# A change to a kernel

A Trainium2 kernel in Tile. Each change is traced through the code before it is run; then its result is given, and at the end why.

## The inputs

From the reference program:

~~~python
D_MODEL = 2048
BATCH = 1
SEQ = 256
DEPTH = 2
S5_WIDTH = D_MODEL // 2
S5_GROUP = 16
S5_GROUPS = S5_WIDTH // S5_GROUP
S5_STATE = 64
RET_WIDTH = D_MODEL // 2
RET_HEADS = 4
RET_HEAD_DIM = RET_WIDTH // RET_HEADS
RET_CHUNK = 128
RET_ROPE_THETA = 10000.0
EVEN_IN_WIDTH = S5_WIDTH + 4 * RET_WIDTH
ATT_HEADS = 16
ATT_KV_HEADS = 4
ATT_HEAD_DIM = D_MODEL // ATT_HEADS
ATT_GROUP = ATT_HEADS // ATT_KV_HEADS
ATT_WINDOW = 128
ATT_BLOCK = 128
ROPE_THETA = 500000.0
ROPE_DIM = ATT_HEAD_DIM // 4
ODD_IN_WIDTH = (ATT_HEADS + 2 * ATT_KV_HEADS) * ATT_HEAD_DIM
D_FF = 4 * D_MODEL
N_EVEN = (DEPTH + 1) // 2
N_ODD = DEPTH // 2
DEEPNORM_ALPHA = (2 * DEPTH) ** 0.25
DEEPNORM_BETA = (8 * DEPTH) ** -0.25
LN_EPS = 1e-5
HEAD_NORM_EPS = 1e-6
NEG_INF = -1e30
kernel_name = 'hybrid_s5_retention_swa_encoder'
F32 = jnp.float32
~~~

The reference program's inputs, by name, type and shape:

~~~text
x: float32 [1, 256, 2048]
ln_g: float32 [2, 2, 2048]
ln_b: float32 [2, 2, 2048]
mlp_w1: float32 [2, 2048, 8192]
mlp_w2: float32 [2, 8192, 2048]
even_w_in: float32 [1, 2048, 5120]
even_w_out: float32 [1, 2048, 2048]
s5_lambda_re: float32 [1, 2, 64, 64]
s5_lambda_im: float32 [1, 2, 64, 64]
s5_log_step: float32 [1, 2, 64]
s5_b_re: float32 [1, 2, 64, 64, 16]
s5_b_im: float32 [1, 2, 64, 64, 16]
s5_c_re: float32 [1, 2, 64, 16, 64]
s5_c_im: float32 [1, 2, 64, 16, 64]
s5_d: float32 [1, 64, 16]
s5_w_glu: float32 [1, 1024, 1024]
s5_b_glu: float32 [1, 1024]
ret_log_decay: float32 [1, 2, 4]
odd_w_in: float32 [1, 2048, 3072]
odd_w_out: float32 [1, 2048, 2048]
attn_sink: float32 [1, 16]
~~~

## The kernel

This version passes the check below. Parts that the changes do not touch are left out, as marked.

~~~python
import math
from contextlib import ExitStack
import numpy as np
import concourse.bass as bass
import concourse.bacc as bacc
import concourse.tile as tile
from concourse import mybir
from concourse.bass_utils import run_bass_kernel_spmd
F32 = mybir.dt.float32
F32R = mybir.dt.float32r
I32 = mybir.dt.int32
AF = mybir.ActivationFunctionType
ALU = mybir.AluOpType
AX = mybir.AxisListType
PSUM = bass.MemoryType.PSUM
DRAM = bass.MemoryType.DRAM
D = 2048
L = 256
FF = 8192
ALPHA = float(4.0 ** 0.25)
NG = FF // 1024
C_ID = 0
C_RC = 128
C_RS = C_RC + 256
C_DF = C_RS + 256
C_OC = C_DF + 512
C_OS = C_OC + 32
C_BAND = C_OS + 32
C_D16 = C_BAND + 512
C_END = C_D16 + 16
MAGIC = 12582912.0
LOG2E = 1.4426950408889634
LN2_HI = 0.693359375
LN2_LO = -2.12194440e-4
PI2_1 = 6.28125
PI2_2 = 0.0019350051879882812
PI2_3 = 2.0 * math.pi - PI2_1 - PI2_2
INV_2PI = 0.15915494309189535
def unit(d, q):
    return q // 4 * 32 + d * 16 + q % 4 * 4
class Trunk:
    def __init__(self, tc, I, out):
        self.tc = tc
        self.nc = tc.nc
        self.I = I
        self.out = out
    def ps(self):
        return self.pp.tile([128, 512], F32, name="ps", tag="ps")
    def tt(self, o, a, b, op):
        self.nc.vector.tensor_tensor(o, a, b, op=op)
    def mul(self, o, a, b):
        self.tt(o, a, b, ALU.mult)
    def add(self, o, a, b):
        self.tt(o, a, b, ALU.add)
    def sub(self, o, a, b):
        self.tt(o, a, b, ALU.subtract)
    def ts(self, o, a, s1, op0, s2=None, op1=None):
        if s2 is None:
            self.nc.vector.tensor_scalar(o, a, s1, None, op0=op0)
        else:
            self.nc.vector.tensor_scalar(o, a, s1, s2, op0=op0, op1=op1)
    def stt(self, o, a, s, b, op0, op1):
        self.nc.vector.scalar_tensor_tensor(o, a, s, b, op0=op0, op1=op1)
    def split(self, hi, lo, src):
        self.nc.scalar.copy(hi, src)
        self.sub(lo, src, hi.bitcast(F32))
    def rsqrt(self, out, v, eps, w):
        ve = self.sm.tile([128, w], F32, name="rs_ve", tag="rs_ve")
        self.ts(ve, v, eps, ALU.add)
        self.nc.gpsimd.tensor_tensor(out, ve, self.mhalf[:, 0:w], op=ALU.pow)
    def load(self, dst, src):
        with self.tc.issue_after(self.last):
            self.nc.sync.dma_start(dst, src)
    def weight_order(self):
        r4, r2 = range(4), range(2)
        o = [("even_w_in", n, kc) for n in (0, 1, 2, 4, 6, 8, 3, 5, 7, 9) for kc in r4]
        o += [("even_w_out", n, kc) for a in (0, 2) for kc in (2, 3) for n in (a, a + 1)]
        o += [("w_glu", n, kc) for n in r2 for kc in r2]
        o += [("even_w_out", n, kc) for n in r4 for kc in r2]
        for l in r2:
            if l == 1:
                o += [("odd_w_in", n, kc) for n in (4, 5, 0, 1, 2, 3) for kc in r4]
                o += [("odd_w_out", *x) for x in self.ODD_OUT] + [("odd_w_out", 3, kc) for kc in r4]
            for g in range(NG + 1):
                if g < NG:
                    o += [("mlp_w1", l, n, kc) for n in (2 * g, 2 * g + 1) for kc in r4]
                if g > 0:
                    o += [("mlp_w2", l, 2 * g - 2 + kc, n) for n in r4 for kc in r2]
        return o
    OA, B0, B1, B2 = 3, 16, 22, 32
    LG, KL, LB, AH, LP = 4, 3, 3, 3, 5
    S4, AS, AT, AO = 6, 0, 6, 8
    IN0, SCAN, OUT0 = 7, 9, 17
    TD, VD, KN, LM, LO, SY, LY, BB = 3, 6, 7, 9, 16, 18, 21, 14
    ODD_OUT = [(0, 0), (0, 1), (0, 2), (1, 0), (1, 1), (1, 2), (0, 3), (1, 3), (2, 0), (2, 1), (2, 2), (2, 3)]
    def weights(self, name, *idx):
        while len(self.wready) <= self.ahead and self.wnext < len(self.worder):
            nm, *ix = self.worder[self.wnext]
            self.wnext += 1
            src = self.I[nm]
            for i in ix:
                src = src[i]
            self.wready.append(((nm, *ix), self.wload(src)))
        key, (ws, self.after) = self.wready.pop(0)
        assert key == (name, *idx), (key, name, idx)
        return ws
    def wload(self, src):
        nc = self.nc
        raw = self.wp.tile([128, 4, 512], F32, name="wraw", tag="wraw")
        self.last = nc.sync.dma_start(raw, src).ins
        res = []
        for b in range(2):
            pool = self.wpools[self.wcount % len(self.wpools)]
            self.wcount += 1
            hi = pool.tile([128, 2, 512], F32R, name="whi", tag="whi")
            lo = pool.tile([128, 2, 512], F32R, name="wlo", tag="wlo")
            src = raw[:, 2 * b:2 * b + 2, :]
            c = nc.scalar.copy(hi, src).ins
            d = nc.vector.tensor_tensor(lo, src, hi.bitcast(F32), op=ALU.subtract).ins
            res += [(hi[:, 0, :], lo[:, 0, :]), (hi[:, 1, :], lo[:, 1, :])]
        return res, (c, d)
    def mm3(self, o, a, b, first, last):
        nc = self.nc
        (ah, al), (bh, bl) = a, b
        nc.tensor.matmul(o, lhsT=ah, rhs=bh, start=first, stop=False)
        nc.tensor.matmul(o, lhsT=ah, rhs=bl, start=False, stop=False)
        nc.tensor.matmul(o, lhsT=al, rhs=bh, start=False, stop=last)
    def at(self, tick, phase, fn):
        self.plan.setdefault((tick, phase), []).append(fn)
    def run_phase(self, phase):
        with ExitStack() as st:
            for k in range(2):
                if self.OA >> k & 1 and self.after:
                    st.enter_context(self.tc.issue_after(self.after[k]))
            for fn in self.plan.pop((self.t, phase), ()):
                fn()
    def pre(self):
        self.t += 1
        self.run_phase(0)
    def mid(self):
        self.run_phase(1)
    def post(self):
        self.run_phase(2)
    def gemm_n(self, lhs, seq, nk, wsrc, evac):
        pss, done = {}, {}
        for n, kc in seq:
            ws = self.weights(*wsrc(n, kc))
            self.pre()
            if n not in pss:
                pss[n], done[n] = [self.ps(), self.ps()], 0
            for kk in range(4):
                if kk == 2:
                    self.mid()
                for m in range(2):
                    self.mm3(pss[n][m], lhs(kc * 4 + kk, m), ws[kk],
                             done[n] == 0 and kk == 0, done[n] == nk - 1 and kk == 3)
            done[n] += 1
            self.post()
            if done[n] == nk:
                for m in range(2):
                    evac(n, m, pss[n][m])
    def gemm_ms(self, lhs, ns, nk, wsrc, evac):
        ws = {}
        for m in range(2):
            for n in ns:
                ps = self.ps()
                for kc in range(nk):
                    if m == 0:
                        ws[n, kc] = self.weights(*wsrc(n, kc))
                    self.pre()
                    for kk in range(4):
                        if kk == 2:
                            self.mid()
                        self.mm3(ps, lhs(kc * 4 + kk, m), ws[n, kc][kk],
                                 kc == 0 and kk == 0, kc == nk - 1 and kk == 3)
                    self.post()
                evac(n, m, ps)
    def gemm_t(self, rhs, n, nk, wsrc, evac):
        nc = self.nc
        pss = [self.ps().rearrange("p (a b) -> p a b", a=2) for _ in range(2)]
        for kc in range(nk):
            ws = self.weights(*wsrc(n, kc))
            self.pre()
            for kk in range(4):
# ... lines 185 to 189 left out
                for f in range(4):
                    c = slice(f * 128, f * 128 + 128)
                    o = pss[f // 2][:, f % 2, :]
                    nc.tensor.matmul(o, lhsT=wh[:, c], rhs=xh, start=(k == 0 and f % 2 == 0), stop=False)
                    nc.tensor.matmul(o, lhsT=wh[:, c], rhs=xl, start=False, stop=False)
                    nc.tensor.matmul(o, lhsT=wl[:, c], rhs=xh, start=False,
                                     stop=(k == 4 * nk - 1 and f % 2 == 1))
            self.post()
        for t in range(2):
            evac(n, t, pss[t])
    def new_xT(self):
        self.xh = [self.gp.tile([128, 8, 256], F32R, name="xh", tag="s8") for _ in range(2)]
        self.xl = [self.gp.tile([128, 8, 256], F32R, name="xl", tag="s8") for _ in range(2)]
    def xT_chunk(self, src, m, c):
        ps = self.ps()
        for j in range(4):
            self.nc.tensor.transpose(ps[:, j * 128:(j + 1) * 128], src[:, j * 128:(j + 1) * 128], self.ident)
        ps = ps.rearrange("p (a b) -> p a b", a=4)
        k0 = (c % 2) * 4
        t = slice(m * 128, m * 128 + 128)
        self.split(self.xh[c // 2][:, k0:k0 + 4, t], self.xl[c // 2][:, k0:k0 + 4, t], ps)
    def x_lhs(self, k, m):
        t = slice(m * 128, m * 128 + 128)
        return self.xh[k // 8][:, k % 8, t], self.xl[k // 8][:, k % 8, t]
    def x_rhs(self, k):
        return self.xh[k // 8][:, k % 8, :], self.xl[k // 8][:, k % 8, :]
    def ln_params(self, pool, tags, l, i, final=False):
        def rows():
            self.lng = pool.tile([128, D], F32, name="lng", tag=tags[0])
            self.load(self.lng, self.I["ln_g"][l, i].partition_broadcast(128))
            self.lnb = pool.tile([128, D], F32, name="lnb", tag=tags[1])
            self.load(self.lnb, self.I["ln_b"][l, i].partition_broadcast(128))
        self.ln_rows = rows
        if final:
            rows()
            return
        self.lnT = self.sm.tile([128, 2, 16], F32, name="lnT", tag="lnT")
        self.load(self.lnT, self.I["ln_T"][l, i])
    def ln_stats(self, m, c):
        if c == 0:
            self.st[m] = self.sm.tile([128, 4, 6], F32, name="st", tag="st")
        self.nc.vector.bn_stats(self.st[m][:, c, :], self.acc[:, m, c * 512:(c + 1) * 512])
    def ln_chunk(self, m, c, mv, rstd):
        nc = self.nc
        ps = self.ps()
        for j in range(4):
            k = c * 4 + j
            nc.tensor.transpose(ps[:, j * 128:(j + 1) * 128], self.acc[:, m, k * 128:(k + 1) * 128], self.ident)
        v = self.scr[0].tile([128, 4, 128], F32, name="lnv", tag=self.scr[1])
        for j in range(4):
# ... lines 240 to 245 left out
    def ln_gain(self, m, c):
        cs = slice(c * 512, (c + 1) * 512)
        a = self.acc[:, m, cs]
        self.mul(a, a, self.lng[:, cs])
        self.add(a, a, self.lnb[:, cs])
    def ln_apply(self, m, final=False, later=0):
        nc = self.nc
        mv = self.sm.tile([128, 2], F32, name="mv", tag="mv")
        nc.vector.bn_aggr(mv, self.st[m].rearrange("p a b -> p (a b)"))
        rstd = self.sm.tile([128, 1], F32, name="rstd", tag="rstd")
# ... lines 256 to 270 left out
    def evac_acc(self, m, n, ps, alpha):
        a = self.acc[:, m, n * 512:(n + 1) * 512]
        if alpha:
            self.stt(a, a, ALPHA, ps, ALU.mult, ALU.add)
        else:
            self.add(a, ps, a)
    def mlp(self, l, hp, final):
        nc = self.nc
        def up(g):
            hh = hp.tile([128, 8, 256], F32R, name="hh", tag="hh")
            hl = hp.tile([128, 8, 256], F32R, name="hl", tag="hl")
            def sq(ps):
                r = hp.tile([128, 512], F32, name="r", tag="r")
                s = hp.tile([128, 512], F32, name="s", tag="s")
                nc.scalar.activation(r, ps, AF.Relu)
                nc.gpsimd.tensor_tensor(s, r, r, op=ALU.mult)
                return s
            def evac_t(n, t, ps):
                s = sq(ps.rearrange("p a b -> p (a b)")).rearrange("p (a b) -> p a b", a=2)
                f = (n % 2) * 4 + t * 2
                self.split(hh[:, f:f + 2, :], hl[:, f:f + 2, :], s)
            def evac_n(n, m, ps):
                s = sq(ps)
                def tr():
                    pt = self.ps()
                    for i in range(4):
                        nc.tensor.transpose(pt[:, i * 128:(i + 1) * 128], s[:, i * 128:(i + 1) * 128], self.ident)
                    t = slice(m * 128, m * 128 + 128)
                    self.split(hh[:, 0:4, t], hl[:, 0:4, t], pt.rearrange("p (a b) -> p a b", a=4))
                self.at(self.t + 2, 0, tr)
# ... lines 301 to 310 left out
            def lhs(k, m):
                t = slice(m * 128, m * 128 + 128)
                return hh[:, k, t], hl[:, k, t]
            def evac(n, m, ps):
                self.evac_acc(m, n, ps, g == 0)
                if last:
                    self.ln_stats(m, n)
                    if n == 3:
                        self.ln_apply(m, final, self.LG)
# ... lines 320 to 325 left out
        for g in range(NG):
            H = up(g)
# ... lines 328 to 334 left out
    def s5_tmp(self, nm):
        i = ("ex_x", "ex_n", "ex_r", "ex_q", "ex_s", "step", "y", "em1", "mag", "th").index(nm)
        if self.tmps[i // 4] is None:
            self.tmps[i // 4] = self.ep.tile([128, 4, 64], F32, name="tmps", tag="s1")
        return self.tmps[i // 4][:, i % 4, :]
    def s5_expm1(self, x, out_e=None, out_m1=None):
        t = self.s5_tmp
        xc, n, r, q, s = t("ex_x"), t("ex_n"), t("ex_r"), t("ex_q"), t("ex_s")
        self.ts(xc, x, -88.1, ALU.max, 88.7, ALU.min)
        self.ts(n, xc, LOG2E, ALU.mult, MAGIC, ALU.add)
        self.ts(n, n, MAGIC, ALU.subtract)
# ... lines 346 to 357 left out
    def cmul(self, o, x, y, t):
        (o_r, o_i), (x_r, x_i), (y_r, y_i) = o, x, y
        self.mul(t[0], x_r, y_r)
        self.mul(t[1], x_i, y_i)
        self.sub(o_r, t[0], t[1])
        self.mul(t[0], x_r, y_i)
        self.mul(t[1], x_i, y_r)
        self.add(o_i, t[0], t[1])
    def s5_params(self):
        nc = self.nc
        ep = self.ep
        t = self.s5_tmp
        lam = ep.tile([128, 3, 64], F32, name="lam", tag="s1")
# ... lines 371 to 402 left out
        self.pw = ep.tile([128, 3, 9, 64], F32, name="pw", tag="pw")
# ... lines 404 to 406 left out
        self.add(pw[:, 0, 1, :], mag, cm1)
        nc.vector.tensor_copy(pw[:, 1, 1, :], sn)
        yield
        nr, ni = em1, sn
        self.add(nr, em1, cm1)
        den, t1, t2 = t("ex_r"), t("ex_x"), t("ex_n")
        self.mul(t1, lr, lr)
        self.mul(t2, li, li)
        self.add(den, t1, t2)
        nc.vector.reciprocal(den, den)
        self.z = ep.tile([128, 2, 64], F32, name="z", tag="s1")
        self.mul(t1, nr, lr)
        self.mul(t2, ni, li)
        self.add(t1, t1, t2)
        self.mul(self.z[:, 0, :], t1, den)
        self.mul(t1, ni, lr)
        self.mul(t2, nr, li)
        self.sub(t1, t1, t2)
        self.mul(self.z[:, 1, :], t1, den)
        yield
        for base, lo, cnt in ((1, 2, 1), (2, 3, 2), (4, 5, 4)):
            tt = [ep.tile([128, cnt, 64], F32, name=f"pwt{i}", tag="s1") for i in range(2)]
            o = tuple(pw[:, r, lo:lo + cnt, :] for r in range(2))
            x = tuple(pw[:, r, 1:1 + cnt, :] for r in range(2))
            b = tuple(pw[:, r, base, :].unsqueeze(1).to_broadcast([128, cnt, 64]) for r in range(2))
            self.cmul(o, x, b, tt)
        self.a8 = ep.tile([128, 2, 2, 64], F32, name="a8", tag="a8")
        nc.scalar.copy(self.a8[:, 0, 0, :], pw[:, 0, 8, :])
        nc.scalar.copy(self.a8[:, 1, 1, :], pw[:, 0, 8, :])
        nc.scalar.copy(self.a8[:, 0, 1, :], pw[:, 1, 8, :])
        nc.scalar.mul(self.a8[:, 1, 0, :], pw[:, 1, 8, :], -1.0)
        self.add(pw[:, 2], pw[:, 0], pw[:, 1])
        self.sub(pw[:, 1], pw[:, 1], pw[:, 0])
        yield
    def s5_bbar(self):
        b = self.b_in
        self.bb = bb = self.gp.tile([128, 2, 64, 16], F32, name="bb", tag="s8")
        for h in range(4):
            cs = slice(16 * h, 16 * h + 16)
            tt = [self.ep.tile([128, 16, 16], F32, name=f"bbt{i}", tag="s2") for i in range(2)]
            z = tuple(self.z[:, r, cs].unsqueeze(2).to_broadcast([128, 16, 16]) for r in range(2))
            self.cmul((bb[:, 0, cs], bb[:, 1, cs]), (b[:, 0, cs], b[:, 1, cs]), z, tt)
            yield
    def s5_pow(self, r, c0, k0, rev):
        a = self.pw[:, r, k0:k0 + 8, c0:c0 + 4]
        if rev:
            a = a[:, ::-1, :]
        return a.rearrange("p k q -> p q k").unsqueeze(3).to_broadcast([128, 4, 8, 16])
    def s5_prod(self, o, x, c0, k0, rev, conj):
        ep = self.ep
        sm = self.sm.tile([128, 4, 16], F32, name="xs", tag="xs", bufs=1)
        self.add(sm, x[:, 0], x[:, 1])
        t = [ep.tile([128, 4, 8, 16], F32, name=f"xt{i}", tag="s2") for i in range(2)]
        xb = [a.unsqueeze(2).to_broadcast([128, 4, 8, 16]) for a in (x[:, 0], x[:, 1], sm)]
        re, dif, tot = (self.s5_pow(r, c0, k0, rev) for r in range(3))
        f = lambda a: a.rearrange("p a b c -> p (a b c)")
        o0, o1 = (o[:, r].rearrange("p a b -> p (a b)") for r in range(2))
        k1 = o[:, 1].rearrange("p q (s c) -> p q s c", s=8)
        self.mul(k1, re, xb[2])
        self.mul(t[0], tot, xb[1])
        self.sub(o0, o1, f(t[0]))
        self.mul(t[1], dif, xb[0])
        if conj:
            self.stt(o1, o1, -1.0, f(t[1]), ALU.mult, ALU.subtract)
        else:
            self.add(o1, o1, f(t[1]))
    def s5_in(self, d, q, tick, vtick):
        nc, ep = self.nc, self.ep
        c0 = unit(d, q)
        st = {}
        def make():
            st["F"] = Fm = ep.tile([128, 2, 4, 128], F32, name="Fm", tag="s4")
            self.s5_prod(Fm, self.bb[:, :, c0:c0 + 4], c0, 1, d == 0, False)
        def trans():
            st["T"] = FT = ep.tile([128, 8, 128], F32, name="FT", tag="s4")
            for r in range(2):
                ps = self.ps()
                for i in range(4):
                    nc.tensor.transpose(ps[:, i * 128:(i + 1) * 128], st["F"][:, r, i, :], self.ident)
                nc.scalar.copy(FT[:, r * 4:r * 4 + 4, :], ps.rearrange("p (a b) -> p a b", a=4))
        def state():
            V = self.ps()
            for r in range(2):
                for i in range(4):
                    g = (q * 4 + i) * 2
                    j = r * 4 + i
                    nc.tensor.matmul(V[:, j * 64:(j + 1) * 64], lhsT=st["T"][:, j, :],
                                     rhs=self.U[:, g:g + 2, :].rearrange("p a b -> p (a b)"), start=True, stop=True)
            V = V.rearrange("p (r i g j) -> p r i g j", r=2, i=4, g=2)
            for h in range(2):
                src = V[h * 64:(h + 1) * 64, :, :, h, :]
                if d == 1:
                    src = src[:, :, :, ::-1]
                nc.scalar.copy(self.G[h * 64:(h + 1) * 64, :, c0:c0 + 4, :], src)
        self.at(tick, 0, make)
        self.at(tick + self.TD // 3, self.TD % 3, trans)
        self.at(tick + self.VD // 3, self.VD % 3, state)
    def s5_scan(self, half, j0, j1):
        ep = self.ep
        ps = slice(32 * half, 32 * half + 32)
        a8 = self.a8[:, :, :, ps]
        G = self.G[:, :, ps, :]
        for j in range(j0, j1):
            t = ep.tile([128, 2, 2, 32], F32, name="sc1", tag="sc1")
            p = G[:, :, :, j - 1].unsqueeze(2).to_broadcast([128, 2, 2, 32])
            self.mul(t, p, a8)
            for x in range(2):
                self.add(G[:, :, :, j], G[:, :, :, j], t[:, x])
    def s5_out(self, q, tick):
        nc, ep = self.nc, self.ep
        st = {"E": [None, None], "c": [None, None]}
        def load_c(d):
            st["c"][d] = c = ep.tile([128, 2, 4, 16], F32, name="c", tag="s1")
            self.load(c, self.I["s5_c"][:, :, unit(d, q):unit(d, q) + 4])
        def make(d):
            c0 = unit(d, q)
            st["E"][d] = Em = ep.tile([128, 2, 4, 128], F32, name="Em", tag="s4")
            self.s5_prod(Em, st["c"][d], c0, 0, d == 1, True)
        def stage(d):
            c0 = unit(d, q)
            S = self.stg[d]
            for h in range(2):
                hs = slice(h * 64, (h + 1) * 64)
                kb = (0 if d == 0 else 64) + 16 * h
                nc.scalar.copy(S[hs, :, :, kb:kb + 16], self.bb[hs, :, c0:c0 + 4])
                yb = (32 if d == 0 else 0) + 32 * h
                if d == 0:
                    nc.scalar.copy(S[hs, :, :, yb + 1:yb + 32], self.G[hs, :, c0:c0 + 4, 0:31])
                else:
                    nc.scalar.copy(S[hs, :, :, yb:yb + 31], self.G[hs, :, c0:c0 + 4, 30::-1])
        def mm(d):
            if d == 0:
                st["YK"] = self.ps()
            YK, S = st["YK"], self.stg[d]
            for i in range(4):
                for r in range(2):
                    w = 128 if d == 0 and r == 0 else 96
                    nc.tensor.matmul(YK[:, i * 128 + 32 * d:i * 128 + 32 * d + w],
                                     lhsT=st["E"][d][:, r, i, :], rhs=S[:, r, i, 0:w],
                                     start=(d == 0 and i == 0 and r == 0),
                                     stop=(d == 1 and i == 3 and r == 1))
            if d == 1:
                YK = YK.rearrange("p (i x) -> p i x", i=4)
                st["KT"] = KT = ep.tile([128, 2, 4, 32], F32, name="KT", tag="s1")
                for e in range(2):
                    nc.scalar.copy(KT[:, e], YK[:, :, 96 * e:96 * e + 32])
                st["y1"] = y1 = ep.tile([128, 4, 64], F32, name="y1", tag="s1")
                nc.scalar.copy(y1, YK[:, :, 32:96])
        def kern():
            kt = self.ps()
            for d in range(2):
                nc.tensor.transpose(kt[:, d * 128:(d + 1) * 128],
                                    st["KT"][:, d].rearrange("p a b -> p (a b)"), self.ident)
            kc = ep.tile([128, 240], F32, name="kc", tag="s1")
            nc.scalar.copy(kc[:, 0:128], kt[:, 128:256])
            nc.scalar.copy(kc[:, 128:240], kt[:, 16:128])
            mid = kc[:, 112:128]
            self.add(mid, kt[:, 0:16], mid)
            self.stt(mid, self.d16, self.s5d[:, q:q + 1], mid, ALU.mult, ALU.add)
            st["kd"] = kd = self.dp.tile([128, 240], F32, name="kd", tag="kd", bufs=3)
            nc.gpsimd.dma_start(kd, kc)
        def load_m():
            st["M"] = Mt = ep.tile([128, 8, 128], F32, name="Mt", tag="s4")
            kv = st["kd"].rearrange("(g c) x -> c g x", g=8)
            for s in range(8):
                nc.gpsimd.dma_start(Mt[16 * s:16 * s + 16], kv[:, :, (7 - s) * 16:(7 - s) * 16 + 128])
        def local():
            yl = self.ps()
            for g in range(8):
                nc.tensor.matmul(yl[:, g * 32:(g + 1) * 32], lhsT=st["M"][:, g, :], rhs=self.U[:, q * 8 + g, :],
                                 start=True, stop=True)
            yv = ep.tile([128, 256], F32, name="yv", tag="s1")
            self.add(yv, yl[:, 0:256], st["y1"].rearrange("p a b -> p (a b)"))
            nc.scalar.activation(yv, yv, AF.Gelu_apprx_tanh)
            st["yv"] = yv
        def store_y():
            yv = st["yv"]
            st["yd"] = yd = self.dp.tile([128, 256], F32, name="yd", tag="yd", bufs=3)
            ydv = yd.rearrange("(g c) (t j) -> t c g j", g=8, t=8)
            for t in range(8):
                nc.sync.dma_start(ydv[t], yv[16 * t:16 * t + 16].rearrange("p (g j) -> p g j", g=8))
        def load_y():
            if q == 0:
                self.yg = self.gp.tile([128, 8, 256], F32, name="yg", tag="s8")
            nc.gpsimd.dma_start(self.yg[:, q, :], st["yd"])
        for d in range(2):
            self.at(tick + d - 1, 0, lambda d=d: load_c(d))
            self.at(tick + d, 0, lambda d=d: (make(d), stage(d)))
            self.at(tick + d, 2, lambda d=d: mm(d))
        for d, fn in ((self.KN, kern), (self.LM, load_m), (self.LO, local), (self.SY, store_y), (self.LY, load_y)):
            self.at(tick + d // 3, d % 3, fn)
    def s5_load_u(self, half):
        nc = self.nc
        if half == 0:
            self.U = self.gp.tile([128, 64, 32], F32, name="U", tag="s8")
        uv = self.u_dr[half].rearrange("(g c) (s j) -> s c g j", c=16, s=8)
        for s in range(8):
            nc.sync.dma_start(self.U[16 * s:16 * s + 16, 32 * half:32 * half + 32, :], uv[s])
    def s5_plan(self, t0):
        nc, ep = self.nc, self.ep
        def start():
            self.G = self.gp.tile([128, 2, 64, 32], F32, name="G", tag="s16")
            self.stg = []
            for d in range(2):
                S = ep.tile([128, 2, 4, 128 - 32 * d], F32, name=f"stg{d}", tag=f"stg{d}")
                nc.gpsimd.memset(S, 0.0)
                self.stg.append(S)
        self.at(t0, 0, start)
        i = 0
        for half in range(2):
            for d in range(2):
                for q in range(4 * half, 4 * half + 4):
                    self.s5_in(d, q, t0 + i, t0 + i + 1)
                    i += 1
        for half in range(2):
            a = t0 + 8 * half + self.SCAN
            for k in range(8):
                self.at(a + k, 0, lambda half=half, k=k: self.s5_scan(half, max(1, 4 * k), 4 * k + 4))
        e0 = t0 + self.OUT0
        for q in range(8):
            self.s5_out(q, e0 + 2 * q)
    def glu_in(self, c):
        if c == 0:
            self.yh = self.gp.tile([128, 8, 256], F32R, name="yh", tag="s8")
            self.yl = self.gp.tile([128, 8, 256], F32R, name="yl", tag="s8")
        cs = slice(2 * c, 2 * c + 2)
        self.split(self.yh[:, cs, :], self.yl[:, cs, :], self.yg[:, cs, :])
    def glu(self):
        nc, ep, gp = self.nc, self.ep, self.gp
        self.sh = gp.tile([128, 8, 256], F32R, name="sh", tag="s8")
        self.sl = gp.tile([128, 8, 256], F32R, name="sl", tag="s8")
        def evac(n, t, ps):
            f = n * 4 + t * 2
            sg = ep.tile([128, 2, 256], F32, name="sg", tag="s2")
            p = ep.tile([128, 2, 256], F32, name="sp", tag="s2")
            for i in range(2):
                nc.scalar.activation(sg[:, i, :], ps[:, i, :], AF.Sigmoid, bias=self.bglu[:, f + i:f + i + 1])
                self.mul(p[:, i, :].rearrange("p (j t) -> p t j", t=8),
                         sg[:, i, :].rearrange("p (t j) -> p t j", t=8),
                         self.yg[:, f + i, :].rearrange("p (t j) -> p t j", t=8))
            self.split(self.sh[:, f:f + 2, :], self.sl[:, f:f + 2, :], p)
        for n in range(2):
            self.gemm_t(lambda k: (self.yh[:, k, :], self.yl[:, k, :]), n, 2,
                        lambda n, kc: ("w_glu", n, kc), evac)
    def ret_rot(self, ps, m, dst, scale):
        nc, ep = self.nc, self.ep
        v = lambda a: a.rearrange("p (h x d) -> p h x d", h=2, x=2)
        cos = self.rc[:, 0, m, :].unsqueeze(1).to_broadcast([128, 4, 128])
        sin = self.rc[:, 1, m, :].unsqueeze(1).to_broadcast([128, 4, 128])
        t1 = ep.tile([128, 512], F32, name="rt1", tag="s2")
        t2 = ep.tile([128, 512], F32, name="rt2", tag="s2")
        w = lambda a: a.rearrange("p (x d) -> p x d", x=4)
        self.mul(w(t1), w(ps), cos)
        self.mul(w(t2), w(ps), sin)
        o = ep.tile([128, 512], F32, name="ro", tag="s2")
        self.sub(v(o)[:, :, 0, :], v(t1)[:, :, 0, :], v(t2)[:, :, 1, :])
        self.add(v(o)[:, :, 1, :], v(t1)[:, :, 1, :], v(t2)[:, :, 0, :])
        def tr():
            pt = self.ps()
            for i in range(4):
                nc.tensor.transpose(pt[:, i * 128:(i + 1) * 128], o[:, i * 128:(i + 1) * 128], self.ident)
            nc.scalar.mul(dst[:, :, m * 128:(m + 1) * 128], pt.rearrange("p (a b) -> p a b", a=4), scale)
        self.at(self.t + 1, 1 + m, tr)
    def ret_scores(self, hp, h, st):
        nc, ep = self.nc, self.ep
        hd = hp * 2 + h
        qT, kT = st["q"], st["k"]
        dt = ep.tile([128, 512], F32, name="dt", tag="s2")
        d2 = ep.tile([128, 512], F32, name="d2", tag="s2")
        nc.scalar.activation(dt, self.diff, AF.Relu, scale=self.lneg[:, hd:hd + 1])
        nc.scalar.activation(d2, self.diff, AF.Relu, scale=self.lg[:, 4 + hd:5 + hd])
        self.add(dt, dt, d2)
        nc.scalar.activation(dt, dt, AF.Exp, scale=-1.0)
        ps = self.ps().rearrange("p (a b) -> p a b", a=2)
        for jt in range(2):
            for x in range(2):
                nc.tensor.matmul(ps[:, jt, :], lhsT=kT[:, 2 * h + x, jt * 128:(jt + 1) * 128],
                                 rhs=qT[:, 2 * h + x, :], start=(x == 0), stop=(x == 1))
        st["P", h] = P = ep.tile([128, 2, 256], F32, name="P", tag="s2")
        self.mul(P, ps, dt.rearrange("p (a b) -> p a b", a=2))
    def ret_out(self, h, st):
        nc = self.nc
        P, v, gt, rt = st["P", h], st["v"], st["g"], st["r"]
        o = self.ps().rearrange("p (a b) -> p a b", a=2)
        for m in range(2):
            for jt in range(2):
                nc.tensor.matmul(o[:, m, :], lhsT=P[:, jt, m * 128:(m + 1) * 128],
                                 rhs=v[:, jt, h * 256:(h + 1) * 256], start=(jt == 0), stop=(jt == 1))
        mv = self.sm.tile([128, 2, 2], F32, name="hmv", tag="hmv")
        for m in range(2):
            s6 = self.sm.tile([128, 6], F32, name="hst", tag="hst")
            nc.vector.bn_stats(s6, o[:, m, :])
            nc.vector.bn_aggr(mv[:, m, :], s6)
        rstd = self.sm.tile([128, 2], F32, name="hrstd", tag="hrstd")
        self.rsqrt(rstd, mv[:, :, 1], 1e-6, 2)
        for m in range(2):
            r = rt[:, m, h * 256:(h + 1) * 256]
            self.stt(r, o[:, m, :], mv[:, m, 0:1], gt[:, m, h * 256:(h + 1) * 256], ALU.subtract, ALU.mult)
            self.ts(r, r, rstd[:, m:m + 1], ALU.mult)
    def ret_T(self, m, st):
        ps = self.ps()
        for i in range(4):
            self.nc.tensor.transpose(ps[:, i * 128:(i + 1) * 128], st["r"][:, m, i * 128:(i + 1) * 128], self.ident)
        t = slice(m * 128, m * 128 + 128)
        self.split(st["T"][:, 0, :, t], st["T"][:, 1, :, t], ps.rearrange("p (a b) -> p a b", a=4))
    def even(self):
        nc, I, at = self.nc, self.I, self.at
        with ExitStack() as st:
            ep = self.ep = Slab(st.enter_context(self.tc.tile_pool(name="even", bufs=1)),
                                {"s4": 9, "s2": 7, "s1": 8, "sc1": 2})
            dp = self.dp = st.enter_context(self.tc.tile_pool(name="evdram", bufs=1, space=DRAM))
            self.tmps = [None] * 3
# ... lines 719 to 722 left out
            def load_x(c):
                xs[c] = x = ep.tile([128, 2, 512], F32, name="x0", tag="s4")
                self.last = nc.sync.dma_start(
                    x, I["x"][:, c * 512:(c + 1) * 512].rearrange("(m p) f -> p m f", m=2)).ins
            def trans_x(c):
                for m in range(2):
                    self.xT_chunk(xs[c][:, m, :], m, c)
            def load_small():
                for nm, sz, src in (("s5d", 8, I["s5_d"]), ("bglu", 8, I["b_glu"]),
# ... lines 732 to 735 left out
                    small[nm] = ep.tile([128, sz], F32, name=nm, tag=nm)
# ... lines 737 to 739 left out
                lneg = ep.tile([128, 8], F32, name="lneg", tag="lneg")
# ... lines 741 to 752 left out
            def load_b():
                self.b_in = self.gp.tile([128, 2, 64, 16], F32, name="b", tag="s8")
                self.load(self.b_in, I["s5_b"])
            at(self.LB, 0, load_b)
            at(3, 0, load_small)
            bbar = self.s5_bbar()
            at(self.BB // 3, self.BB % 3, lambda: [None for _ in par])
            for h in range(4):
                d = (self.B0, self.B1, self.B2, self.B2 + 12)[h]
                at(d // 3, d % 3, lambda: next(bbar))
            self.u_dr = [dp.tile([512, 256], F32, name=f"u_dr{i}", tag=f"u_dr{i}") for i in range(2)]
            def evac_u(n, t, ps):
                u = ep.tile([128, 2, 8, 32], F32, name="u", tag="s2")
                for i in range(2):
                    nc.scalar.copy(u[:, i], ps[:, i, :].rearrange("p (j s) -> p s j", s=8))
                nc.gpsimd.dma_start(self.u_dr[n][t * 256:t * 256 + 256].rearrange("(i p) x -> p i x", i=2),
                                   u.rearrange("p i s j -> p i (s j)"))
            for half in range(2):
                at(4 + 4 * half, 0, lambda half=half: self.s5_load_u(half))
            self.s5_plan(self.IN0)
            for n in range(2):
                self.gemm_t(self.x_rhs, n, 4, lambda n, kc: ("even_w_in", n, kc), evac_u)
            rs = []
            for hp in range(2):
                R = {}
                rs.append(R)
                R["q"] = ep.tile([128, 4, 256], F32, name="qT", tag="s4")
                R["k"] = ep.tile([128, 4, 256], F32, name="kT", tag="s4")
                R["v"] = ep.tile([128, 2, 512], F32, name="v", tag="s4")
                R["g"] = ep.tile([128, 2, 512], F32, name="gt", tag="s4")
                evs = [lambda n, m, ps, R=R: self.ret_rot(ps, m, R["q"], 1.0),
                       lambda n, m, ps, R=R: self.ret_rot(ps, m, R["k"], 1.0 / 16.0),
                       lambda n, m, ps, R=R: nc.scalar.copy(R["v"][:, m, :], ps),
                       lambda n, m, ps, R=R: nc.scalar.activation(R["g"][:, m, :], ps, AF.Silu)]
                t = 8 + 16 * hp
                def alloc(R=R):
                    R["r"] = ep.tile([128, 2, 512], F32, name="rt", tag="s4")
                    R["T"] = self.gp.tile([128, 2, 4, 256], F32R, name="rr", tag="s8")
# ... lines 791 to 800 left out
            def load_xr():
                for m in range(2):
                    x = self.gp.tile([128, D], F32, name="xr", tag="s8")
                    self.load(x, I["x"][m * 128:(m + 1) * 128, :])
                    xr.append(x)
            at(self.t + 1, 0, load_xr)
            def r_lhs(k, m):
                t = slice(m * 128, m * 128 + 128)
                T = rs[k // 4 - 2]["T"]
                return T[:, 0, k % 4, t], T[:, 1, k % 4, t]
            def evac(n, m, ps):
                a = xr[m][:, n * 512:(n + 1) * 512]
                self.stt(a, a, ALPHA, ps, ALU.mult, ALU.add)
            for c in range(4):
                at(max(self.t + 4 + c, 45 + c), 2, lambda c=c: self.glu_in(c))
            self.gemm_n(r_lhs, [(n, kc) for a in (0, 2) for kc in (2, 3) for n in (a, a + 1)], 2,
                        lambda n, kc: ("even_w_out", n, kc), evac)
# ... lines 818 to 823 left out
    def even_out(self, xr, hp):
        self.acc = self.gp.tile([128, 2, D], F32, name="acc", tag="s16")
        self.ln_params(hp, ("hh", "hl"), 0, 0)
        self.new_xT()
        def lhs(k, m):
            t = slice(m * 128, m * 128 + 128)
            return self.sh[:, k, t], self.sl[:, k, t]
        def evac(n, m, ps):
            cs = slice(n * 512, (n + 1) * 512)
            self.add(self.acc[:, m, cs], ps, xr[m][:, cs])
            self.ln_stats(m, n)
            if n == 3:
                self.ln_apply(m)
        src = lambda n, kc: ("even_w_out", n, kc)
        self.gemm_n(lhs, [(n, kc) for n in range(2) for kc in range(2)], 2, src, evac)
        self.gemm_ms(lhs, [2, 3], 2, src, evac)
    def odd_rot(self, ps, m, o):
        ep = self.ep
        v = ps.rearrange("p (h d) -> p h d", h=4)
        self.nc.scalar.copy(o, v)
        t1 = ep.tile([128, 4, 32], F32, name="ot1", tag="s05")
        t2 = ep.tile([128, 4, 32], F32, name="ot2", tag="s05")
# ... lines 846 to 853 left out
    def odd_T(self, ps, m, dst, later=0):
        ep = self.ep
        o = ep.tile([128, 4, 128], F32, name="oro", tag="s2")
        self.odd_rot(ps, m, o)
        def tr():
            pt = self.ps()
            for i in range(4):
                self.nc.tensor.transpose(pt[:, i * 128:(i + 1) * 128], o[:, i, :], self.ident)
            t = slice(m * 128, m * 128 + 128)
            self.split(dst[0][:, :, t], dst[1][:, :, t], pt.rearrange("p (a b) -> p a b", a=4))
        self.at(self.t + 1 + later, m, tr)
    def odd_att(self, g, m, qT, kT, v, om, tick):
        nc, ep, sm = self.nc, self.ep, self.sm
        ms = slice(m * 128, m * 128 + 128)
        st = {}
        def scores():
            st["s"] = sc = ep.tile([128, 4, 256], F32, name="sc", tag="s4")
# ... lines 871 to 876 left out
            nm = sm.tile([128, 4], F32, name="nm", tag="nm")
            nc.vector.tensor_reduce(nm, sc, axis=AX.X, op=ALU.max)
            sk = self.sink[:, g * 4:g * 4 + 4]
            self.tt(nm, nm, sk, ALU.max)
            es = sm.tile([128, 4], F32, name="es", tag="es")
            self.sub(es, sk, nm)
            self.ts(nm, nm, -1.0, ALU.mult)
            den = sm.tile([128, 4], F32, name="den", tag="den")
# ... lines 885 to 891 left out
        def trans():
            st["p"] = pT = [ep.tile([128, 2, 512], F32R, name=f"pT{i}", tag="s4") for i in range(2)]
            for jt in range(2):
                ps = self.ps()
                for i in range(4):
                    nc.tensor.transpose(ps[:, i * 128:(i + 1) * 128], st["s"][:, i, jt * 128:(jt + 1) * 128], self.ident)
                self.split(pT[0][:, jt, :], pT[1][:, jt, :], ps)
        def outp():
            ps = self.ps()
            for jt in range(2):
                self.mm3(ps, [x[:, jt, g * 128:(g + 1) * 128] for x in v], [x[:, jt, :] for x in st["p"]],
                         jt == 0, jt == 1)
            self.split(om[:, 0, :, ms], om[:, 1, :, ms], ps.rearrange("p (a b) -> p a b", a=4))
        for d, fn in ((self.AS, scores), (self.AT, trans), (self.AO, outp)):
            self.at(tick + d // 3, d % 3, fn)
    def odd(self):
        nc, I = self.nc, self.I
        mix = []
        with ExitStack() as st:
            ep = self.ep = Slab(st.enter_context(self.tc.tile_pool(name="odd", bufs=1)),
                                {"s4": self.S4, "s2": 3, "s05": 4})
            self.scr = (ep, "s2")
            kT = [ep.tile([128, 4, 256], F32R, name=f"kT{i}", tag=f"kT{i}") for i in range(2)]
            src = lambda n, kc: ("odd_w_in", n, kc)
            def consts():
                oc = ep.tile([128, 64], F32, name="oc", tag="oc")
                self.load(oc, I["cst"][:, C_OC:C_OC + 64])
                self.oc = oc.rearrange("p (a b c) -> p a b c", a=2, b=2)
                self.band = ep.tile([128, 2, 256], F32, name="band", tag="band")
                self.load(self.band.rearrange("p a b -> p (a b)"), I["cst"][:, C_BAND:C_BAND + 512])
                self.sink = ep.tile([128, 16], F32, name="sink", tag="sink")
                self.load(self.sink, I["attn_sink"].partition_broadcast(128))
# ... lines 924 to 926 left out
            v = self.gp.tile([128, 2, 2, 512], F32R, name="v", tag="s8")
            v = [v[:, 0], v[:, 1]]
            self.gemm_n(self.x_lhs, k4(5), 4, src, lambda n, m, ps: self.split(v[0][:, m, :], v[1][:, m, :], ps))
            for g in range(4):
                qT = [ep.tile([128, 4, 256], F32R, name=f"qT{i}", tag="s4") for i in range(2)]
# ... lines 932 to 934 left out
                def alloc(om=om):
                    om[0] = self.gp.tile([128, 2, 4, 256], F32R, name="om", tag="s8")
# ... lines 937 to 941 left out
    def odd_out(self, mix, hp):
        def lhs(k, m):
            t = slice(m * 128, m * 128 + 128)
            om = mix[k // 4][0]
            return om[:, 0, k % 4, t], om[:, 1, k % 4, t]
        def evac(n, m, ps):
            self.evac_acc(m, n, ps, True)
            self.ln_stats(m, n)
            if n == 3:
                self.ln_apply(m)
        src = lambda n, kc: ("odd_w_out", n, kc)
# ... lines 953 to 958 left out
    def run(self):
        nc, tc = self.nc, self.tc
        self.st = [None, None]
        self.plan = {}
        self.t = -1
        self.after = None
        self.worder, self.wnext, self.wready, self.ahead = self.weight_order(), 0, [], 1
        with ExitStack() as st:
            e = st.enter_context
            cp = e(tc.tile_pool(name="const", bufs=1))
            self.sm = e(tc.tile_pool(name="small", bufs=2))
            self.wp = e(tc.tile_pool(name="wraw", bufs=2))
            wa = e(tc.tile_pool(name="wa", bufs=4))
            self.wpools = [wa]
            self.wcount = 0
            self.gp = Slab(e(tc.tile_pool(name="glob", bufs=1)), {"s8": 8, "s16": 1})
            self.pp = e(tc.tile_pool(name="pp", bufs=8, space=PSUM))
            self.ident = cp.tile([128, 128], F32, name="ident")
            nc.sync.dma_start(self.ident, self.I["cst"][:, C_ID:C_ID + 128])
            self.mhalf = cp.tile([128, 2], F32, name="mhalf")
            nc.vector.memset(self.mhalf, -0.5)
            xr = self.even()
            self.wpools.append(e(tc.tile_pool(name="wb", bufs=4)))
            self.ahead = self.AH
            with tc.tile_pool(name="mlp0", bufs=2) as hp:
# ... lines 984 to 987 left out
            with tc.tile_pool(name="mlp1", bufs=2) as hp:
                self.scr = (hp, "r")
                self.odd_out(mix, hp)
                self.mlp(1, hp, True)
class Slab:
    def __init__(self, pool, bufs):
        self.pool, self.bufs = pool, bufs
    def tile(self, shape, dtype, name, tag, bufs=None):
        return self.pool.tile(shape, dtype, name=name, tag=tag, bufs=bufs or self.bufs.get(tag, 1))
def const_table():
# ... lines 998 to 1000 left out
    pos = np.arange(L, dtype=f)
    def cs(half, theta):
        inv = (f(1.0) / (f(theta) ** (np.arange(half, dtype=f) / f(half)))).astype(f)
        ang = (pos[:, None] * inv[None, :]).astype(f)
        return np.cos(ang).astype(f), np.sin(ang).astype(f)
    def lay(a):
        return a.reshape(2, 128, -1).transpose(1, 0, 2).reshape(128, -1)
# ... lines 1008 to 1018 left out
    cst[:, C_D16:C_D16 + 16] = np.tile(np.eye(16, dtype=f), (8, 1))
    return cst
def chunks(w):
    K, N = w.shape
    return np.ascontiguousarray(w.reshape(K // 512, 4, 128, N // 512, 512).transpose(3, 0, 2, 1, 4))
def lay_out(a):
    def gp(v):
        r = v.reshape(2, 2, 16, 2, 64, *v.shape[3:])
        r = np.moveaxis(r, (3, 4, 1), (0, 1, 2))
        return r.reshape(128, 64, *v.shape[3:])
# ... lines 1029 to 1053 left out
def kernel(**inputs):
    arrays = lay_out({k: np.asarray(v) for k, v in inputs.items()})
    nc = bacc.Bacc("TRN2", target_bir_lowering=False, num_devices=1)
    I = {k: nc.dram_tensor(f"in_{k}_dram", v.shape, mybir.dt.from_np(v.dtype), kind="ExternalInput").ap()
         for k, v in arrays.items()}
    out = nc.dram_tensor("out_0_dram", (L, D), F32, kind="ExternalOutput").ap()
    with tile.TileContext(nc) as tc:
        Trunk(tc, I, out).run()
    r = run_bass_kernel_spmd(nc, [{f"in_{k}_dram": v for k, v in arrays.items()}], core_ids=[0])
    return r.results[0]["out_0_dram"].reshape(1, L, D)
~~~

## The check

Each version is built for the chip and then run in the instruction-level simulator with its race detector on. The run must end, and the outputs must be finite and agree with the reference within bounds. A version can fail by a data race, a semaphore race, a deadlock, NaN or inf, wrong values, a read of memory that it has not written, or a refusal by the build. The simulator fills memory that was never written with NaN and refuses most reads of bytes that still belong to an earlier tile. Tile gives a tile its slot at its first write; tiles of one tag take their slots in the order in which the code first writes them, while other ready work may be reordered; a deadlock over slots is found when the kernel is built.

## Change 1, to the kernel above

~~~diff
--- before.py
+++ after.py
@@ -90,8 +90,8 @@
     OA, B0, B1, B2 = 3, 16, 22, 32
     LG, KL, LB, AH, LP = 4, 3, 3, 3, 5
     S4, AS, AT, AO = 6, 0, 6, 8
-    IN0, SCAN, OUT0 = 7, 9, 17
-    TD, VD, KN, LM, LO, SY, LY, BB = 3, 6, 7, 9, 16, 18, 21, 14
+    IN0, SCAN, OUT0 = 7, 28, 17
+    TD, VD, WD, KN, LM, LO, TO, SY, LY, BB = 3, 6, 7, 7, 9, 15, 16, 18, 21, 14
     ODD_OUT = [(0, 0), (0, 1), (0, 2), (1, 0), (1, 1), (1, 2), (0, 3), (1, 3), (2, 0), (2, 1), (2, 2), (2, 3)]
     def weights(self, name, *idx):
         while len(self.wready) <= self.ahead and self.wnext < len(self.worder):
@@ -485,22 +485,28 @@
                     nc.tensor.transpose(ps[:, i * 128:(i + 1) * 128], st["F"][:, r, i, :], self.ident)
                 nc.scalar.copy(FT[:, r * 4:r * 4 + 4, :], ps.rearrange("p (a b) -> p a b", a=4))
         def state():
-            V = self.ps()
+            ps = self.ps()
+            V = ps[:, 0:256].rearrange("p (r h n) -> p r h n", r=2, h=2)
+            FT = st["T"].rearrange("p (r i) x -> p r i x", r=2)
+            for h in range(2):
+                for i in range(4):
+                    nc.tensor.matmul(V[32 * i:32 * i + 32, :, h, :],
+                                     lhsT=self.U[:, (q * 4 + i) * 2 + h, :],
+                                     rhs=FT[:, :, i, h * 64:(h + 1) * 64], start=True, stop=True)
+            st["V"] = Vs = ep.tile([128, 2, 2, 64], F32, name="Vs", tag="s1")
+            nc.scalar.copy(Vs.rearrange("p r h n -> p (r h n)"), ps[:, 0:256])
+        def turn():
+            ps = self.ps()
             for r in range(2):
-                for i in range(4):
-                    g = (q * 4 + i) * 2
-                    j = r * 4 + i
-                    nc.tensor.matmul(V[:, j * 64:(j + 1) * 64], lhsT=st["T"][:, j, :],
-                                     rhs=self.U[:, g:g + 2, :].rearrange("p a b -> p (a b)"), start=True, stop=True)
-            V = V.rearrange("p (r i g j) -> p r i g j", r=2, i=4, g=2)
-            for h in range(2):
-                src = V[h * 64:(h + 1) * 64, :, :, h, :]
-                if d == 1:
-                    src = src[:, :, :, ::-1]
-                nc.scalar.copy(self.G[h * 64:(h + 1) * 64, :, c0:c0 + 4, :], src)
+                nc.tensor.transpose(ps[:, r * 128:(r + 1) * 128], st["V"][:, r].rearrange("p h n -> p (h n)"), self.ident)
+            src = ps[:, 0:256].rearrange("p (r i j) -> p r i j", r=2, i=4)
+            if d == 1:
+                src = src[:, :, :, ::-1]
+            nc.scalar.copy(self.G[:, :, c0:c0 + 4, :], src)
         self.at(tick, 0, make)
         self.at(tick + self.TD // 3, self.TD % 3, trans)
         self.at(tick + self.VD // 3, self.VD % 3, state)
+        self.at(tick + self.WD // 3, self.WD % 3, turn)
     def s5_scan(self, half, j0, j1):
         ep = self.ep
         ps = slice(32 * half, 32 * half + 32)
@@ -573,8 +579,15 @@
         def local():
             yl = self.ps()
             for g in range(8):
-                nc.tensor.matmul(yl[:, g * 32:(g + 1) * 32], lhsT=st["M"][:, g, :], rhs=self.U[:, q * 8 + g, :],
-                                 start=True, stop=True)
+                a, i = g // 4, g % 4
+                nc.tensor.matmul(yl[32 * i:32 * i + 32, a * 128:(a + 1) * 128], lhsT=self.U[:, q * 8 + g, :],
+                                 rhs=st["M"][:, g, :], start=True, stop=True)
+            st["yl"] = ys = ep.tile([128, 256], F32, name="ys", tag="s1")
+            nc.scalar.copy(ys, yl[:, 0:256])
+        def total():
+            yl = self.ps()
+            for a in range(2):
+                nc.tensor.transpose(yl[:, a * 128:(a + 1) * 128], st["yl"][:, a * 128:(a + 1) * 128], self.ident)
             yv = ep.tile([128, 256], F32, name="yv", tag="s1")
             self.add(yv, yl[:, 0:256], st["y1"].rearrange("p a b -> p (a b)"))
             nc.scalar.activation(yv, yv, AF.Gelu_apprx_tanh)
@@ -593,7 +606,7 @@
             self.at(tick + d - 1, 0, lambda d=d: load_c(d))
             self.at(tick + d, 0, lambda d=d: (make(d), stage(d)))
             self.at(tick + d, 2, lambda d=d: mm(d))
-        for d, fn in ((self.KN, kern), (self.LM, load_m), (self.LO, local), (self.SY, store_y), (self.LY, load_y)):
+        for d, fn in ((self.KN, kern), (self.LM, load_m), (self.LO, local), (self.TO, total), (self.SY, store_y), (self.LY, load_y)):
             self.at(tick + d // 3, d % 3, fn)
     def s5_load_u(self, half):
         nc = self.nc
@@ -619,9 +632,9 @@
                     self.s5_in(d, q, t0 + i, t0 + i + 1)
                     i += 1
         for half in range(2):
-            a = t0 + 8 * half + self.SCAN
+            a = t0 + 8 * half + self.SCAN // 3
             for k in range(8):
-                self.at(a + k, 0, lambda half=half, k=k: self.s5_scan(half, max(1, 4 * k), 4 * k + 4))
+                self.at(a + k, self.SCAN % 3, lambda half=half, k=k: self.s5_scan(half, max(1, 4 * k), 4 * k + 4))
         e0 = t0 + self.OUT0
         for q in range(8):
             self.s5_out(q, e0 + 2 * q)
~~~

### Trace

1. Hunks in diff order.
   - Constants: `SCAN` 9 becomes 28. New `WD` = 7 and `TO` = 16. `LO` 16 becomes 15.
   - `state`: operands are swapped. One PSUM `ps` tile is written in four 32-partition strips over columns 0:256, then copied to a new `Vs` (tag `s1`, 1 KiB).
   - `turn` (new): a second `ps` tile, two transposes, and a copy into `self.G`.
   - `s5_scan` scheduling: tick from `SCAN // 3`, phase from `SCAN % 3`.
   - `local`: operands are swapped, and a new `ys` (tag `s1`, 1 KiB) is written. `total` (new) transposes it back, adds `y1` and applies the Gelu. The schedule loop gains `(self.TO, total)`.

2. Does the new `state` compute the same sums? `make` fills `F[(h n), r, i, (s c)]`. `trans` stores `FT[(s c), r*4+i, (h n)]`. The old product gave V[(h n), r, i, g, j] and kept only g equal to h, from group (q*4+i)*2+h.
   - The new line takes `lhsT=self.U[:, (q * 4 + i) * 2 + h, :]`, which is [128, 32], and `rhs=FT[:, :, i, h * 64:(h + 1) * 64]`, which is [128, 2, 64].
   - The output `V[32 * i:32 * i + 32, :, h, :]` is [32, 2, 64]. Its row 32i+j holds (r, n) for that group.
   - First trip h=0, i=0: partitions 0:32, columns 0:64 and 128:192, group 8q. Middle trip h=0, i=3: partitions 96:128, group 8q+6. Last trip h=1, i=3: partitions 96:128, columns 64:128 and 192:256, group 8q+7.
   - The eight trips cover all 128 partitions by 256 columns, so the copy into `Vs` reads only written words.

3. Is a 32-partition output legal on TensorE, and do the `start=True` flags hurt? The Trainium skill's TensorE page takes the column tile from the output's start partition, at 0/32/64/96. All four starts used are in that set.
   - K is 128 in every trip, so no two matmuls sit in different row tiles. The PSUM page forbids only different row tiles in one bank together and allows different column tiles.
   - At h=1 the flag clears the bits of the same bank and quadrant that h=0 wrote. Clearing touches bits and not data, and no group here accumulates over more than one matmul. Nothing from h=0 is lost.
   - Output columns number 128, within one bank. Operands are fp32 in SBUF, output fp32 in PSUM.

4. Does `turn` put values where the scan expects them? `st["V"][:, r].rearrange("p h n -> p (h n)")` is [(i j), (h n)], 128 by 128. Its transpose lands at `ps[:, r*128:(r+1)*128]` as [(h n), (i j)].
   - `src` is viewed as (r, i, j) with i=4, so j=32, and goes to `self.G[:, :, c0:c0 + 4, :]`, shape [128, 2, 4, 32]. Both sides agree.
   - For d=1 the j axis is reversed, as the removed block did. The two half-partition copies become one full copy, and every byte they wrote is still written.

5. Does the scan still come after the last G write in code order? `WD` = 7 gives tick +2, phase 1. With t0 = 7, unit i=0 turns at tick 9, and i=7 (the last of half 0) at tick 16, phase 1.
   - `SCAN` 28 gives 28 // 3 = 9 and 28 % 3 = 1, so half 0's k=0 runs at tick 16, phase 1. Both sit in the same plan list.
   - `at` appends, and the `s5_in` loop runs before the scan loop in `s5_plan`, so `turn` precedes the scan. Half 1: i=15 turns at tick 24, phase 1, and its scan starts at tick 24, phase 1, again second in the list.
   - At tick 16 the i=7 `state` is in phase 0, so `st["V"]` exists before `turn`.

6. Does any `stage` read G before the scan ends? Half 0's k=7 is at tick 23, phase 1. `s5_out(0)` first stages at e0 = 24, phase 0. Half 1's k=7 is at tick 31, phase 1, and q=4 stages at 24+8 = 32, phase 0. One phase boundary remains in each case, and Tile tracks the dependency on G itself.

7. Is `local` plus `total` the old result? With a = g // 4 and i = g % 4, row 32i+j, column a*128+x holds the sum of U[p, g, j] M[p, g, x].
   - g=0 writes partitions 0:32, columns 0:128. g=3 writes 96:128, columns 0:128. g=7 writes 96:128, columns 128:256. The 256 columns are full before `nc.scalar.copy(ys, yl[:, 0:256])`.
   - The transpose of block a puts x on partitions and 32i+j on columns, at a*128+32i+j = 32g+j. That is the old `yl` layout.
   - The add then has one PSUM input and `y1` in SBUF, which VectorE allows.
   - `local` sits at T+5 phase 0, `total` at T+5 phase 1, `store_y` at T+6 phase 0. `st["yl"]` and `st["yv"]` are set before their readers. `load_m` at T+3 precedes `local`, so its move one phase earlier keeps its producer.

8. Can tag `s1` (8 slots) run out and deadlock? During input, `z` lives until tick 14 phase 2 and each `Vs` lives from phase 0 to phase 1 of one tick. `Vs` of i=15 dies at tick 24 phase 1 while only the first `c` tiles are alive.
   - During output, take (T+5, 0). Alive are `y1` of q and q+1, `ys` of q, `c` of d=1 for q+2, and `c` of d=0 for q+3. That is five.
   - `total` then adds `yv`, six at most, before `ys` and `y1` of q are released. `KT` and `y1` of q+2 come only in phase 2, and `kc` dies with its DMA.
   - Eight slots therefore suffice in code order. Each new tile is 256 fp32 words, the size of `tmps`, so the slot does not grow.

9. Can PSUM's eight slots jam? `state`, `turn`, `local` and `total` each take one tile and evacuate it inside the same function. The widest printed GEMM, the pair order in `gemm_n`, holds four, and `YK` holds one more. One transient makes six.
   - `turn`'s first transpose waits for ScalarE's copy into `Vs`, which waits for earlier matmuls and for its `s1` slot (step 8). That chain has no back edge.

10. Is phase 1 run at the ticks used? `gemm_n` calls `self.mid()` at kk == 2. Ticks 8 to 47 are `gemm_n` by `weight_order` (32 chunks, then 8), and the first `turn` is tick 9, the last `total` tick 38+5 = 43. The left-out lines of `gemm_t` cover none of these ticks.

11. Weighing. No fault was met on the printed lines. The riskiest new access is the strip-wise PSUM write `V[32 * i:32 * i + 32, :, h, :]`. It is closed by the legal starts 0/32/64/96 and by full coverage before `nc.scalar.copy(Vs...)`. A refusal by the builder of the strip at 96 is the leftover risk. The forecast is that the version passes.

Verdict before the run: it passes the check (chance of passing: 85 in 100).

### Result

The version passed the check.

## Why change 1 passed

A near version read memory that it had not written, or went out of bounds:

~~~text
RuntimeError: Attempt to read data for sbuf tensor G_743 (id: 88) accessed memory that's partially uninitialized
~~~

From that version to this one:

~~~diff
--- before.py
+++ after.py
@@ -91,5 +91,5 @@
     LG, KL, LB, AH, LP = 4, 3, 3, 3, 5
     S4, AS, AT, AO = 6, 0, 6, 8
-    IN0, SCAN, OUT0 = 7, 9, 17
+    IN0, SCAN, OUT0 = 7, 28, 17
     TD, VD, WD, KN, LM, LO, TO, SY, LY, BB = 3, 6, 7, 7, 9, 15, 16, 18, 21, 14
     ODD_OUT = [(0, 0), (0, 1), (0, 2), (1, 0), (1, 1), (1, 2), (0, 3), (1, 3), (2, 0), (2, 1), (2, 2), (2, 3)]
@@ -633,7 +633,7 @@
                     i += 1
         for half in range(2):
-            a = t0 + 8 * half + self.SCAN
+            a = t0 + 8 * half + self.SCAN // 3
             for k in range(8):
-                self.at(a + k, 0, lambda half=half, k=k: self.s5_scan(half, max(1, 4 * k), 4 * k + 4))
+                self.at(a + k, self.SCAN % 3, lambda half=half, k=k: self.s5_scan(half, max(1, 4 * k), 4 * k + 4))
         e0 = t0 + self.OUT0
         for q in range(8):
~~~

The change is most easily broken at the gap between the last write of `self.G` and the first scan read. `turn` now does the copy `nc.scalar.copy(self.G[:, :, c0:c0 + 4, :], src)` at `WD` = 7, one phase after `state`.

Unit i=7 (d=1, q=3) starts at tick 14, so its `turn` runs at tick 16, phase 1. Its columns are `unit(1, 3)` = 28 to 31, inside half 0's slice 0:32.

In the near version `SCAN` is 9, and the line `self.at(a + k, 0, ...)` puts half 0's k=0 at tick 16, phase 0. The code then issues `p = G[:, :, :, j - 1]` for j=1 before columns 28 to 31 are written. Half 1 has the same gap at tick 24. That is the message: a read of `G_743` that is "partially uninitialized". Tile can only order a read after a write that the code has already issued.

With `SCAN` = 28 the scan is at tick 16, phase 1. `s5_plan` appends it after `turn` in the same list, so the copy is issued first. The kernel before the change wrote G in `state` itself at phase 0, also ahead of the scan in its list.

The rule comes from the code and the message. The layout holds too: eight strip matmuls fill 128 partitions by 256 columns before the copy to `Vs`.

On a chip. No chip run of this version is shown, and a pass in the simulator leaves that open.

The trace in hindsight. The forecast was right. Step 5 decided it: both `turn` and the scan fall at tick 16, phase 1 and tick 24, phase 1, and `at` keeps append order.

Step 6 says "One phase boundary remains in each case". From tick 23, phase 1 to tick 24, phase 0 there are two boundaries, with phase 2 between them; ticks 31 and 32 are alike. The conclusion stands.

Step 10 takes ticks 8 to 39 as `gemm_n`, but the call is in left-out lines; `weight_order` gives only the 32 chunks. That no GEMM holds more than step 9's four rests partly on the same lines.

The pass settles the doubt over the strip at partition 96 and the `s1` and PSUM slot counts for this build.

To carry over. When a producer in a hand-made tick plan moves to a later phase, recompute the tick, phase and append position of the last unit's write against the first reader of the shared buffer, for each half.
